# A change to a kernel

A Trainium2 kernel in raw Bass. Each change is traced through the code before it is run; then its result is given, and at the end why.

## The inputs

From the reference program:

~~~python
D_MODEL = 1024
BATCH = 1
SEQ = 512
DEPTH = 1
SB_HEADS = 8
SB_HEAD_DIM = 64
SB_WIDTH = SB_HEADS * SB_HEAD_DIM
SB_BLOCK = 128
POOL_WINDOWS = (2, 4, 8, 16)
POOL_GROUPS = 4
POOL_GROUP_DIM = 64
POOL_WIDTH = POOL_GROUPS * POOL_GROUP_DIM
GM_GROUPS = 4
GM_GROUP_DIM = 64
GM_WIDTH = GM_GROUPS * GM_GROUP_DIM
GM_CHUNK = 128
N_BRANCH = 3
D_FF = 4 * D_MODEL
RMS_EPS = 1e-6
IN_SIZES = (SB_WIDTH, SB_WIDTH, SB_WIDTH, POOL_WIDTH, GM_WIDTH, GM_WIDTH, N_BRANCH * D_MODEL)
D_IN = sum(IN_SIZES)
IN_SPLITS = tuple(int(s) for s in np.cumsum(IN_SIZES)[:-1])
GRID_W = 64
CTX_LEN = 256
N_MOD = 6
DIFF_HEADS = 4
DIFF_DH = 64
DIFF_VD = 2 * DIFF_DH
ATTN_WIDTH = DIFF_HEADS * DIFF_VD
HY_WIDTH = D_MODEL - ATTN_WIDTH
HY_ORDER = 2
HY_DIRS = 2
HY_EMB_DIM = 33
HY_BANDS = (HY_EMB_DIM - 1) // 2
HY_FILTER_ORDER = 64
HY_DECAY_TARGET = 1e-2
HY_FAST_DECAY_PCT = 0.3
HY_SLOW_DECAY_PCT = 1.5
Q_COLS = DIFF_HEADS * 2 * DIFF_DH
K_COLS = Q_COLS
V_COLS = ATTN_WIDTH
D_FF_2 = 2816
def setup_inputs(seed=0):
    out = dict(first_inputs(seed))
    for name, value in second_inputs(seed + 1).items():
        if name != "x":
            out[name + "_2"] = value
    return out
def setup_inputs(seed=0):
    import zlib
    import numpy as np
    out = dict(_drawn_inputs(seed))
    spreads = {}
    factors = {'gm_gain': 4.725,
     'b_spatial': 3.06,
     'ctx_2': 5.292,
     'c_ctx_2': 3.176,
     'b_mod_2': 7.126,
     'norm_mix_2': 8.0,
     'norm_ffn_2': 8.0,
     'lam_q1_2': 64.0,
     'lam_k1_2': 8.0,
     'lam_q2_2': 23.056,
     'lam_k2_2': 8.0,
     'subln_2': 40.313,
     'hy_conv_b_2': 43.025,
     'hy_b1_2': 3.642,
     'hy_b2_2': 2.741,
     'hy_freq_2': 8.0,
     'hy_norm_2': 39.978,
     'ffn_conv_b_2': 44.365,
     'final_norm_2': 2.799}
    for name, (base, spread) in spreads.items():
        noise = np.random.default_rng([zlib.crc32(name.encode()), seed]).standard_normal(out[name].shape)
        drawn = base * np.exp(spread * noise) if base else spread * noise
        out[name] = __import__('jax').numpy.asarray(drawn.astype(out[name].dtype))
    for name, factor in factors.items():
        out[name] = (out[name] * factor).astype(out[name].dtype)
    return out
~~~

## The kernel

This version passes the check below. Parts that the changes do not touch are left out, as marked.

~~~python
import numpy as np
import concourse.bass as bass
from concourse import mybir
from concourse.alu_op_type import AluOpType as ALU
from contextlib import ExitStack
F32 = mybir.dt.float32
F32R = mybir.dt.float32r
ACT = mybir.ActivationFunctionType
P = 128
S = 512
D = 1024
CHUNK = 2048
UNIT = 1024
SLOTS = 4
# ... lines 15 to 36 left out
    def wide(name, c0, n, ks, w=512):
# ... lines 38 to 62 left out
    for hf in range(2):
# ... lines 64 to 106 left out
PLAN = plan()
UNITS, AT, MODS = [], {}, []
for _j, (_kind, _blocks) in enumerate(PLAN):
# ... lines 110 to 113 left out
    for _b in _blocks:
        if _w % UNIT == 0:
            UNITS.append([_j, _w, 0])
        AT.setdefault(_b[:3], []).append((len(UNITS) - 1, _w % UNIT, _b[3]))
# ... lines 118 to 123 left out
for _u in range(NU):
    for _i, _m in enumerate(MODS):
        if _m[2] == _u:
            for _h in range(2):
                RAW_AT["mod", _i, _h] = len(RAW_AT)
    if _u not in PRE:
        RAW_AT["unit", _u, 0] = len(RAW_AT)
# ... lines 131 to 136 stand in the diff
    return AT[name, r, c][occ][0]
class Waits:
    def __init__(self, engine, signal):
        self.engine, self.find, self.past = engine, signal, {}
    def wait_ge(self, name, n):
        s, before = self.find(name)
        if n > 0 and self.past.get(s.name, 0) < before + n:
            self.past[s.name] = before + n
            self.engine.wait_ge(s, before + n)
SHARED = {"sq": (("n1", 4), ("gm", 4), ("o", 8), ("nc", 2), ("nf", 8), ("s2", 4), ("n5", 4), ("o2", 8), ("dn", 8)),
          "sx": (("n2", 4), ("n3", 4)),
          "r": (("n1", 1), ("gm", 1), ("n2", 4), ("nc", 1), ("n3", 4), ("n5", 1)),
          "v": tuple((n, 8) for n in ("no", "nf", "n4", "nl")),
# ... lines 150 to 163 stand in the diff
          "p_score": (("p_sc", 32), ("p_ds", 16)),
          "p_weight": (("p_lk", 32), ("p_dt", 16)),
          "p_value": (("p_val", 32), ("p_dv", 16)),
          "p_narrow": (("p_ff", 32), ("p_up", 44)),
          "p_wide": (("p_o", 8), ("p_fo", 16), ("p_o2", 8), ("p_dn", 16)),
          "p_subn": (("p_sub", 1), ("p_sn", 4)),
          "high": (("qk_hi", 8), ("mx_hi", 4), ("ot_hi", 4), ("ef_hi", 4), ("g_hi", 12), ("ff_hi", 32), ("qk2_hi", 8),
# ... lines 171 to 177 left out
          "v_narrow": (("ff_sq", 32), ("uc_v", 154)),
# ... lines 179 to 216 left out
def program(nc, a):
    ctx = ExitStack()
    with ctx:
        base = (nc.sbuf_base + 63) // 64 * 64
        names, sems, BANK = {}, {}, {}
# ... lines 222 to 229 left out
        def sem(name):
            return signal(name)[0]
        X = at("X", 0, [P, 4, D])
# ... lines 233 to 236 left out
        HTh, HTl = at("HTh", 16, [P, 8, S], F32R), at("HTl", 32, [P, 8, S], F32R)
# ... lines 238 to 263 left out
        XN3, XN4 = at("xn3", 168, [P, 4, S]), at("xn4", 96, [P, 4, D])
# ... lines 265 to 273 left out
        LAMT = at("lamt", 203, [P, S])
        PPT = at("pp", 205, [P, NPP])
        SMT = at("small", 206.125, [P, 160])
        SRT = at("smallring", 206.75, [P, 128])
        WPT = at("wpool", 207.25, [P, 2, 64])
        RD = at("rd", 207.25, [P, 32])
        PS = ctx.enter_context(nc.psum_tensor("PS", [P, 8, S], F32))
# ... lines 281 to 284 left out
        MOD, MODC, SILU = SMT[:, 0:48], SMT[:, 48:64], SMT[:, 64:80]
        AX, AC, AFF = SMT[:, 80:88], SMT[:, 88:96], SMT[:, 96:104]
        LAM, SUBG, LR, SUBR = SMT[:, 104:105], SMT[:, 105:106], SMT[:, 106:110], SMT[:, 110:158]
# ... lines 288 to 290 left out
        N4, NL, N5 = SRT[:, 24:48], SRT[:, 48:72], SRT[:, 72:88]
        def T(k, n=S):
            return TMP[:, k, 0:n]
        def pp(name, i=0, n=1):
            return PPT[:, PP[name][0] + i:PP[name][0] + i + n]
        def f32(x):
            return x.bitcast(F32)
        def half(x, i, n):
            return x[:, i, n * S:(n + 1) * S]
# ... lines 300 to 308 left out
        TURNED = ((slice(0, 256), slice(0, 256)), (slice(256, 512), slice(511, 255, -1)))
        SWAP = [(p + 16) % 32 for p in range(32)]
        CONV = ((0, slice(1, 256), slice(0, 255)), (2, slice(0, 255), slice(1, 256)),
                (2, slice(255, 256), slice(511, 512)), (0, slice(511, 512), slice(255, 256)),
                (0, slice(256, 511), slice(257, 512)), (2, slice(257, 512), slice(256, 511)))
# ... lines 314 to 318 left out
        def HSLOT(j):
            return j if j < AHEAD else j % 2
        def ED_READY(o, c):
            return ("ed_lp" if c % 2 else "ed_lo", 2 * o + c // 2 + 1)
        def O_READY(c):
            return ("o2_lo", c + 1) if c < 4 else ("n5_lo", c - 3)
        def NORM_LOW(k):
# ... lines 326 to 331 stand in the diff
            return (key + "_xp", (q if key == "o2" else 8 + q) + 1) if q < 6 else (key + "_xv", q - 5)
        def FO_OUT(hf, n, i):
            return 4 * n + i + 1 if hf == 0 else 8 + 2 * i + 1 if n else i + 1
        def tensor_program(engine):
            e = Waits(engine, signal)
            drained = [None] * 8
            place = {}
# ... lines 339 to 341 left out
            turns = [tuple(range(7))]
            def bank(key, s, n, among=None):
                among = among or turns[0]
                i = place.get(among, -1) + 1
                place[among] = i
                b = among[i % len(among)]
                if drained[b] is not None:
                    e.wait_ge(drained[b][0], drained[b][1])
                drained[b] = (s, n)
                BANK[key] = b
                return b
            def mm(out, l, r, start, stop):
                return nc.tensor.matmul(out, l, r, start=start, stop=stop, skip_group_check=True)
            def mm3(out, l, r, start, stop):
                i = mm(out, l[0], r[0], start, False)
                if fresh[0]:
                    fresh[0] = False
                    i.then_inc(sem("w_used"), 1)
                mm(out, l[0], r[1], False, False)
                return mm(out, l[1], r[0], False, stop)
            def tp(out, in_):
                return nc.tensor.transpose(out, in_, IDENT)
# ... lines 364 to 377 left out
            def weights(name, r, c, occ=0):
                u, o, n = AT[name, r, c][occ]
                if u != at_unit[0]:
                    assert u == at_unit[0] + 1
                    flush(mods_before(u))
                    at_unit[0] = u
                    fresh[0] = u > 0
                    s, n_low = lows(u)
                    e.wait_ge(s, n_low)
                k = u % SLOTS
                return WH[k][:, o:o + n], WL[k][:, o:o + n]
            def held(name, r, c):
# ... lines 390 to 402 left out
            def turn_x(k):
# ... lines 404 to 407 left out
                m.then_inc(sem("p_n1"), 1)
# ... lines 409 to 411 left out
            def feature_group(key, s, n, c, ready, done):
                b = bank(key, s, n, RING6)
                for k in KT:
                    if key == ("proj", 0) and k < 4:
                        turn_x(k + 4)
                    e.wait_ge(ready, k + 1)
                    m = mm3(PS[:, b, :], weights("w_in", k * P, c), HT(k), k == 0, k == 7)
                m.then_inc(sem(done), 1)
            def token_step(key, k, c, w, done):
                wk = weights("w_in", k * P, c)
                for i in range(4):
                    h, l = HT(k)
                    m = mm3(PS[:, BANK[key, i], :w], (h[:, i * P:(i + 1) * P], l[:, i * P:(i + 1) * P]), wk, k == 0, k == 7)
                    if k == 7:
                        m.then_inc(sem(done), 1)
# ... lines 427 to 563 left out
            for m in range(EARLY, 8):
                q = m - EARLY
                for g in range(3):
                    b = bank(("gate", q, g), "g_sig", 3 * q + g + 1)
                    for k in KT:
                        i = mm3(PS[:, b, :], weights("w_in", k * P, 2304 + g * D + m * P), HT(k), k == 0, k == 7)
                    i.then_inc(sem("p_gate"), 1)
                for g, (name, ks, o) in enumerate((("w_br_sb", 4, 0), ("w_br_pool", 2, 4), ("w_br_gm", 2, 6))):
                    b = bank(("branch", q, g), "g_mul", 3 * q + g + 1)
                    for k in range(ks):
                        i = mm3(PS[:, b, :], weights(name, k * P, m * P), OT(o + k), k == 0, k == ks - 1)
                    i.then_inc(sem("p_br"), 1)
            def wide(n, key, s, count, name, ks, x, done, ready=None, between=None):
                bs = [bank((key, 4 * n + i), s, count(i)) for i in range(4)]
                for j, k in enumerate(ks):
                    if between:
                        between(j)
                    wk = weights(name, k * P, n * S)
                    if ready:
                        e.wait_ge(*ready(j))
                    h, l = x(j)
                    for i in range(4):
                        m = mm3(PS[:, bs[i], :], (h[:, i * P:(i + 1) * P], l[:, i * P:(i + 1) * P]), wk, j == 0,
# ... lines 587 to 593 stand in the diff
                        bs.append(bank((key, 4 * n + i), s, count(i), among))
                    h, l = x(j)
                    m = mm3(PS[:, bs[i], :], (h[:, i * P:(i + 1) * P], l[:, i * P:(i + 1) * P]), wk, j == 0, j == last)
                    if j == last:
                        m.then_inc(sem(done), 1)
                for j in range(head):
                    wk = weights(name, ks[j] * P, n * S)
                    if ready:
                        e.wait_ge(*ready(j))
                    for i in range(4):
                        step(i, j, wk)
                for i in range(4):
                    for j in range(head, last + 1):
                        take = weights if i == 3 or (i == 0 and j == head) else held
# ... lines 608 to 613 stand in the diff
            for n, half_of in ((0, wide), (1, rows)):
                half_of(n, "out", "o_sq", lambda i: 4 * n + i + 1, "w_out", KT, lambda k: tile(MTh, MTl, k), "p_o", mt_ready)
            def spectrum(o, part):
                q = 2 * o + part
                e.wait_ge(f"d_tab{part}", 32 * (o + 1))
                if part:
                    among = first_part(o)
                else:
                    among = tuple(BANK["out" if o == 0 else ("fo", 1), i] for i in range(1, 5))
                for f in range(2):
                    bank(("spec", q, f, 0), "sp_d", 8 * o + 4 * part + 2 * f + 2, among)
                    bank(("spec", q, f, 1), "sp_q", 4 * o + 2 * part + f + 1, among)
                for k in range(4):
                    w = weights((o, part, k), 0, 0)
                    for f in range(2):
                        c = k * 256 + f * P
                        t = TAB[o][part]
                        i = mm3(PS[:, BANK["spec", q, f, k // 2], :], (t[:, 0, c:c + P], t[:, 1, c:c + P]), w,
# ... lines 632 to 639 left out
            def shifted_out(key):
                return lambda k: (key + ("_za" if k % 2 else "_zv"), k // 2 + 1)
            def turn(key, kd, xn, ready, s, done, among=tuple(range(8))):
                for k in range(kd):
                    b = bank((key, k), *s(k), among)
                    for i in range(4):
                        e.wait_ge(ready, i + 1)
                        r = tp(PS[:, b, i * P:(i + 1) * P], xn[:, i, k * P:(k + 1) * P])
                    r.then_inc(sem(done), 1)
# ... lines 649 to 653 left out
            for hf in range(2):
# ... lines 655 to 662 left out
                def context(j):
                    if j % 3 == 2 and j < 12:
# ... lines 665 to 672 left out
                        m.then_inc(sem("p_nc"), 1)
                ffs = ("w_ff_out", range(16 * hf, 16 * hf + 16), FF, "p_fo", lambda k: ("ff_lo", 16 * hf + k + 1))
                for n in range(2):
                    if hf and n:
                        rows(n, ("fo", hf), "fo_y", lambda i: FO_OUT(hf, n, i), *ffs)
                    else:
                        wide(n, ("fo", hf), "fo_y" if hf else "fo_c", lambda i: FO_OUT(hf, n, i), *ffs,
                             between=context if hf else None)
# ... lines 681 to 689 left out
            for m in range(4):
                b = bank(("q2", m), "rp_cp", m + 1, None if m else others(1))
                for k in KT:
                    e.wait_ge(*LOW_DONE("n3", k))
# ... lines 694 to 763 left out
            RING4, ACC = (0, 1, 2, 3), (4, 5, 6, 7)
# ... lines 765 to 845 left out
            def wide2(n, banks, parts):
                for j, (x, c) in enumerate(parts):
                    wk = weights("w_out_2", c * P, n * S)
                    e.wait_ge(*O_READY(c))
                    h, l = x[0][:, c % 4, :], x[1][:, c % 4, :]
                    for i in range(4):
                        m = mm3(PS[:, banks[i], :], (h[:, i * P:(i + 1) * P], l[:, i * P:(i + 1) * P]), wk, c == 0,
                                c == 7)
                        if c == 7:
                            m.then_inc(sem("p_o2"), 1)
            O2, O3 = (O2h, O2l), (O3h, O3l)
            banks0 = [bank(("o2", i), "o2_v", i + 1, RING4) for i in range(4)]
# ... lines 858 to 885 stand in the diff
                    c0 = 0 if first_m == 0 else 8
                    (rows if first_m and n else wide)(n, ("dn", first_m), "dn_v", lambda i: c0 + 4 * n + i + 1,
                                                      "ffn_w_down_2", range(first_m, first_m + count), FF, "p_dn",
                                                      lambda k: ("ug_lo", first_m + k + 1))
        def scalar_program(engine):
            e = Waits(engine, signal)
            act = nc.scalar.activation
            done = [0]
            def weights(upto):
                while done[0] <= min(upto, NU - 1):
                    u = done[0]
                    if u not in PRE:
                        i, n = RAW_AT["unit", u, 0], UNITS[u][2]
                        e.wait_ge(f"d_raw{i % RAWS}", 16 * (i // RAWS + 1))
                        if u >= SLOTS:
                            e.wait_ge("w_used", u - SLOTS + 1)
                        act(WH[u % SLOTS][:, :n], RAW[i % RAWS][:, :n], ACT.Copy).then_inc(sem("w_hi"), 1)
                    done[0] += 1
            def tables(name):
                nc.scalar.preload_act_table_set(name)
            def root(out, sums, dim, s, count):
                e.wait_ge(s, count)
                return act(out, sums, ACT.Sqrt, scale=1.0 / dim, bias=1e-6)
            tables("sqrt_and_others")
            for i in range(4):
                e.wait_ge(f"d_x{i}", 16)
                act(Y[:, i, :], X[:, i, :], ACT.Square, accum_out=N1[:, i:i + 1]).then_inc(sem("n1_sq"), 1)
            root(N1[:, 8:12], N1[:, 0:4], D, "n1_sq", 4).then_inc(sem("n1_rt"), 1)
            e.wait_ge("d_c", 32)
            weights(0)
            for k in KT:
                if k % 4 == 0:
                    weights(k // 4)
                e.wait_ge("p_n1", k + 1)
                act(HTh[:, k, :], PS[:, BANK["n1", k], :], ACT.Copy, scale=pp("g_mix_pre", k)).then_inc(sem("n1_hi"), 1)
            act(SILU, pp("c_2", 0, 16), ACT.Silu).then_inc(sem("silu"), 1)
            def first(k):
                if k < 4:
# ... lines 924 to 926 left out
                    if k < 2:
                        act(PT[:, k, :], ps, ACT.Copy).then_inc(sem("proj_ev"), 1)
                    else:
                        act(GU[:, k - 2, :], ps, ACT.Gelu_apprx_tanh).then_inc(sem("proj_ev"), 1)
                elif k < 12:
# ... lines 932 to 939 left out
                    act(QKh[:, j, :], PS[:, BANK["qk", j], :], ACT.Copy,
                        **({"scale": 0.125} if j < 4 else {})).then_inc(sem("qk_hi"), 1)
                else:
                    weights(unit("w_in", (k - 12) * P, 1024) + SLOTS - 1)
                    if k == 19:
                        for t in range(4):
                            e.wait_ge("p_v", t + 1)
                            act(V1[:, t, :], PS[:, BANK["v", t], :], ACT.Copy).then_inc(sem("v_ev"), 1)
            def second(k):
# ... lines 949 to 951 left out
                elif k < 11:
                    i, o = divmod(k - 3, 2)
                    if o == 0:
# ... lines 955 to 957 left out
                        act(DEC[:, :], DELT[:, :], ACT.Exp, scale=pp("negt", i)).then_inc(sem("dec"), 1)
                elif k == 13:
# ... lines 960 to 963 left out
                    root(NG[:, 8:12], NG[:, 0:4], 256, "gm_sq", 4).then_inc(sem("gm_rt"), 1)
                elif k == 14:
                    tables("natural_log_exp_and_others")
                elif k >= 16:
                    q = k - 16
                    if q < 2:
                        e.wait_ge("p_mix", q + 1)
                        act(OTh[:, 4 + q, :], PS[:, BANK["mix", q], :], ACT.Copy,
                            scale=pp("pool_scale", q)).then_inc(sem("mx_hi"), 1)
                    else:
                        e.wait_ge("mx_gu", q - 1)
                        act(OTh[:, 4 + q, :], T(3 + 2 * (q - 2)), ACT.Copy).then_inc(sem("mx_hi"), 1)
                        if q == 3:
                            act(NEG[:, :, :], CST[:, 1:3, :], ACT.Copy).then_inc(sem("neg"), 1)
# ... lines 978 to 1087 left out
                act(HTh[:, k, :], PS[:, BANK["n2", k], :], ACT.Copy, scale=pp("g_ff_pre", k)).then_inc(sem("n2_hi"), 1)
# ... lines 1089 to 1123 left out
            for k in KT:
# ... lines 1125 to 1127 left out
                act(ZC[:, k, :], PS[:, BANK["nc", k // 2], k % 2 * 256:k % 2 * 256 + 256], ACT.Identity,
                    scale=AC[:, k:k + 1], bias=MODC[:, k:k + 1]).then_inc(sem("nc_za"), 1)
# ... lines 1130 to 1149 left out
            def shifted(key, kd, w, slots, gain, shift, dh):
                def close(k):
                    e.wait_ge(key + ("_za" if k % 2 else "_zv"), k // 2 + 1)
                    act(dh[:, k, :], T(slots[k % len(slots)], w), ACT.Copy).then_inc(sem(key + "_hi"), 1)
                for k in range(kd):
                    if k % 2:
                        e.wait_ge("p_" + key, k + 1)
                        if k >= len(slots):
                            e.wait_ge(*LOW_DONE(key, k - len(slots)))
                        act(T(slots[k % len(slots)], w), PS[:, BANK[key, k], :w], ACT.Identity, scale=gain[:, k:k + 1],
                            bias=shift[:, k:k + 1]).then_inc(sem(key + "_za"), 1)
                    if k > 1:
                        close(k - 2)
                for k in (kd - 2, kd - 1):
                    close(k)
# ... lines 1165 to 1178 left out
                act(dh, T(2 + r % 3), ACT.Copy, **({"scale": 0.125} if r < 4 else {})).then_inc(sem("qk2_hi"), 1)
# ... lines 1180 to 1210 left out
            def diff_values(n):
# ... lines 1212 to 1214 left out
                act(O2F[:, h, qb * P:(qb + 1) * P], PS[:, BANK["dv", n], 256:384], ACT.Copy,
                    scale=SUBG).then_inc(sem("dv_o"), 1)
# ... lines 1217 to 1233 left out
            def conv_center(j):
# ... lines 1235 to 1238 left out
                act(T(HSLOT(j)), PS[:, BANK["hy", j], :], ACT.Identity, scale=pp("hy_conv_w_2", 12 + j),
                    bias=pp("hy_conv_b_2", j)).then_inc(sem("hc_a"), 1)
            def hyena_turn(j):
                e.wait_ge("p_ht", j + 1)
                act(U[:, :, j * P:(j + 1) * P], PS[:, BANK["ht", j], :].rearrange("p (i c) -> p i c", i=4),
                    ACT.Copy).then_inc(sem("u_ev"), 1)
# ... lines 1245 to 1265 left out
            def fold(o):
                for c in range(4):
                    e.wait_ge("fd_v", 4 * o + c + 1)
                    act(EDh[:, c, :], T(2 + c), ACT.Copy).then_inc(sem("ed_hi"), 1)
            def sub_diag(h):
                e.wait_ge("sub_v", 7)
                e.wait_ge("p_sn", h)
                for i in range(4):
                    act(NDG[:, i * P:(i + 1) * P], IDENT, ACT.Copy,
                        scale=SUBR[:, 32 + 4 * h + i:33 + 4 * h + i]).then_inc(sem("sn_dg"), 1)
            def sub_high(h):
                e.wait_ge("sn_v", h + 1)
                act(O2h[:, h, :], NO2[:, :], ACT.Copy).then_inc(sem("o2_hi"), 1)
# ... lines 1279 to 1281 left out
            def spectral(n):
                for c in range(2):
# ... lines 1284 to 1286 left out
                    act(YS[n % 3][0][:, c, :], T(2 + 2 * (n % 2) + c), ACT.Copy).then_inc(sem("ys_hi"), 1)
            for o in range(2):
                for f in range(4):
                    weights(unit("dft_f", 128, f * P, o) + SLOTS - 1)
                    spectral(4 * o + f)
                    if f == 0 and o == 0:
                        e.wait_ge("sub_v", 4)
                        act(SUBR[:, 16:32], SUBR[:, 16:32], ACT.Sqrt, scale=2.0 ** -8,
                            bias=1e-6 * 2.0 ** -8).then_inc(sem("sub_rt"), 1)
# ... lines 1296 to 1311 left out
                for i in range(2):
                    e.wait_ge("p_bw", 4 * o + 4)
                    act(T(2 + 3 * i), PS[:, BANK["acc", o, 2 + i], :], ACT.Copy).then_inc(sem("ac_q"), 1)
# ... lines 1315 to 1324 left out
            engine.dma_start(X[:, :, :], a["xs"].rearrange("(t p) d -> p t d", p=P)).then_inc(sem("d_xb"), 16)
            for i in range(4):
                e.wait_ge(*Z_READY(1, i))
                act(XN3[:, i, :], U[:, i, 0:512], ACT.Square, accum_out=N5[:, i:i + 1]).then_inc(sem("n5_sq"), 1)
            root(N5[:, 8:12], N5[:, 0:4], 512, "n5_sq", 4).then_inc(sem("n5_rt"), 1)
            weights(unit("w_out_2", 3 * P, 0) + SLOTS - 1)
            for k in range(4):
                e.wait_ge("p_n5", k + 1)
                act(O3h[:, k, :], PS[:, BANK["n5", k], :], ACT.Copy, scale=pp("hy_norm_2", k)).then_inc(sem("n5_hi"), 1)
            def square_o2(i, n):
# ... lines 1335 to 1352 stand in the diff
                    e.wait_ge("p_up", 2 * m + 1)
                    e.wait_ge("ug_lo", m - 3)
                    z = T(m % 4)
                    act(z, PS[:, BANK["up", m, 0], :], ACT.Identity, scale=pp("ffn_conv_w_2", 22 + m),
                        bias=pp("ffn_conv_b_2", m)).then_inc(sem("up_a"), 1)
                    e.wait_ge("uc_v", 7 * m + 6)
                    act(z, z, ACT.Gelu).then_inc(sem("up_g"), 1)
                    e.wait_ge("uc_v", 7 * m + 7)
                    if first_m:
                        e.wait_ge("p_dn", 8)
                    act(FFh[:, m - first_m, :], z, ACT.Copy).then_inc(sem("ug_hi"), 1)
                if first_m:
                    tables("sqrt_and_others")
                for n in range(2):
                    weights(unit("ffn_w_down_2", (first_m + count - 1) * P, n * S) + SLOTS - 1)
                    for i in range(4 if first_m else 0):
# ... lines 1369 to 1372 left out
                        if n:
                            root(NL[:, 16 + i:17 + i], NL[:, 8 + i:9 + i], D, "nl_v", 2 * i + 1).then_inc(sem("nl_rt"), 1)
        def vector_program(engine):
            e = Waits(engine, signal)
            tt, ts, stt = nc.vector.tensor_tensor, nc.vector.tensor_scalar, nc.vector.scalar_tensor_tensor
            low, summed, added = [0], [0], [0]
            def accumulate(i, h):
# ... lines 1380 to 1392 left out
                for k in range(4 * h, 4 * h + 4):
                    for o, part in enumerate(parts):
                        acc, c = ACCM[:, part, :], SILU[:, 8 * o + k:8 * o + k + 1]
                        if k == 0:
                            ts(acc, r[:, k % 4, :], c, None, ALU.mult).then_inc(sem("mod_acc"), 1)
                        else:
                            e.wait_ge("mod_acc", n0 + (k - 1) * len(parts) + o + 1)
                            stt(acc, r[:, k % 4, :], c, acc, ALU.mult, ALU.add).then_inc(sem("mod_acc"), 1)
            def close_mod(i):
                _, m, _ = MODS[i]
                bias = pp("b_mod_2", 2 * m, 2)
                e.wait_ge("mod_mm", i + 1)
                tt(MOD[:, 2 * m:2 * m + 2], PS[:, 7, 0:2], bias, ALU.add).then_inc(sem("mod_add"), 1)
                if m < 8:
                    tt(MODC[:, 2 * m:2 * m + 2], PS[:, 7, 2:4], bias, ALU.add).then_inc(sem("mod_add"), 1)
            def weights(upto):
                while low[0] <= min(upto, NU - 1):
                    u = low[0]
                    begun = summed[0] < len(MODS) and MODS[summed[0]][2] == u
                    if begun:
                        accumulate(summed[0], 0)
                    if u not in POOL_LOW and u not in PRE:
                        n, k = UNITS[u][2], u % SLOTS
                        e.wait_ge("w_hi", highs(u))
                        tt(WL[k][:, :n], RAW[RAW_AT["unit", u, 0] % RAWS][:, :n], f32(WH[k][:, :n]),
                           ALU.subtract).then_inc(sem("lo_dve"), 1)
                    if begun:
                        accumulate(summed[0], 1)
                        summed[0] += 1
                    while added[0] < summed[0] and MOD_UNIT[added[0]] + SLOTS - 1 <= u:
                        close_mod(added[0])
                        added[0] += 1
                    low[0] += 1
# ... lines 1426 to 1428 left out
            for i in range(4):
                ts(Y[:, i, :], X[:, i, :], N1[:, 12 + i:13 + i], None, ALU.mult).then_inc(sem("n1_xn"), 1)
            e.wait_ge("d_c", 32)
            for k in KT:
# ... lines 1433 to 1435 left out
                stt(HTl[:, k, :], PS[:, BANK["n1", k], :], pp("g_mix_pre", k), f32(HTh[:, k, :]), ALU.mult,
                    ALU.subtract).then_inc(sem("n1_lo"), 1)
            def first(k):
                if k < 4:
                    weights(unit("w_in", 0, 1536 + k * P) + SLOTS - 1)
                elif k < 12:
# ... lines 1442 to 1446 left out
                    if j < 4:
                        stt(QKl[:, j, :], PS[:, BANK["qk", j], :], 0.125, f32(QKh[:, j, :]), ALU.mult,
                            ALU.subtract).then_inc(sem("qk_lo"), 1)
# ... lines 1450 to 1589 left out
            def total(r, i, s, sq):
                e.wait_ge(sq, 4 + i + 1)
                tt(r[:, 8 + i:9 + i], r[:, 2 * i:2 * i + 1], r[:, 2 * i + 1:2 * i + 2], ALU.add).then_inc(sem(s), 1)
            def factor(r, i, s, rt):
                e.wait_ge(rt, i + 1)
                nc.vector.reciprocal(r[:, 20 + i:21 + i], r[:, 16 + i:17 + i]).then_inc(sem(s), 1)
                e.wait_ge(s, 2 * i + 2)
# ... lines 1597 to 1694 left out
            def shifted(key, kd, w, slots, gain, shift, dh, dl):
                def close(k):
                    if k % 4 != 1:
                        e.wait_ge(key + "_hi", k + 1)
                        tt(dl[:, k, :], T(slots[k % len(slots)], w), f32(dh[:, k, :]),
                           ALU.subtract).then_inc(sem(key + "_lo"), 1)
                for k in range(kd):
                    if k % 2 == 0:
                        e.wait_ge("p_" + key, k + 1)
                        e.wait_ge("ax", 2 if key == "n3" else 3)
                        if k >= len(slots):
                            e.wait_ge(*LOW_DONE(key, k - len(slots)))
                        ts(T(slots[k % len(slots)], w), PS[:, BANK[key, k], :w], gain[:, k:k + 1], shift[:, k:k + 1],
                           ALU.mult, ALU.add).then_inc(sem(key + "_zv"), 1)
                    if key == "n3" and k == 2:
                        spectrum(1, 0)
                    if key == "n3" and k == 6:
                        e.wait_ge("nc_lp", 2)
                    if k > 1:
                        close(k - 2)
                for k in (kd - 2, kd - 1):
                    close(k)
# ... lines 1717 to 1765 left out
            lp = LAMT[:, 256:384].rearrange("p (i c) -> p i c", i=2)
# ... lines 1767 to 1840 left out
            def spectral(n):
# ... lines 1842 to 1852 left out
                tt(T(k0), T(k0), T(6), ALU.subtract).then_inc(sem("pr_v"), 1)
                e.wait_ge("pr_v", 6 * n + 4)
                tt(T(k2), T(k2), T(7), ALU.add).then_inc(sem("pr_v"), 1)
# ... lines 1856 to 1865 left out
            ts(fits, q, 2.0 ** 100, 0.0625, ALU.is_lt, ALU.mult).then_inc(sem("sub_v"), 1)
            ts(r, q, 2.0 ** 100, 2.0 ** 21, ALU.min, ALU.mult).then_inc(sem("sub_v"), 1)
# ... lines 1868 to 1903 left out
            for i in range(4):
                ts(XN3[:, i, :], U[:, i, 0:512], N5[:, 12 + i:13 + i], None, ALU.mult).then_inc(sem("n5_xn"), 1)
            weights(unit("w_out_2", 3 * P, 0) + SLOTS - 1)
            for k in range(4):
                e.wait_ge("n5_hi", k + 1)
                stt(O3l[:, k, :], PS[:, BANK["n5", k], :], pp("hy_norm_2", k), f32(O3h[:, k, :]), ALU.mult,
                    ALU.subtract).then_inc(sem("n5_lo"), 1)
            def out_2(i, n):
                q = 4 * n + i
                x = half(X, i, n)
                e.wait_ge("p_o2", q + 1)
                e.wait_ge("spr_ev", 4)
                if q >= 4:
                    e.wait_ge(*X_READY("o2", q - 4))
                tt(T(q % 4), PS[:, BANK["o2", q], :], BC[1][:, n * S:(n + 1) * S], ALU.mult).then_inc(sem("o2_v"), 1)
                if q >= 6:
# ... lines 1920 to 1925 stand in the diff
            u = TAIL["w_out_2"]
# ... lines 1927 to 1938 stand in the diff
                    weights(unit("ffn_w_up_2", 0, m * P) + SLOTS - 1)
                    e.wait_ge("up_a", m + 1)
                    for i, (w, do, di) in enumerate(CONV):
                        e.wait_ge("uc_v", 7 * m + i)
                        stt(z[:, do], ps[:, di], pp("ffn_conv_w_2", 22 * w + m), z[:, do], ALU.mult,
                            ALU.add).then_inc(sem("uc_v"), 1)
                    weights(unit("ffn_w_up_2", 0, 2816 + m * P) + SLOTS - 1)
                    e.wait_ge("up_g", m + 1)
                    e.wait_ge("p_up", 2 * m + 2)
                    tt(z, z, PS[:, BANK["up", m, 1], :], ALU.mult).then_inc(sem("uc_v"), 1)
                for n in range(2):
                    weights(unit("ffn_w_down_2", (first_m + count - 1) * P, n * S) + SLOTS - 1)
                    for i in range(4):
                        q = 4 * n + i
                        c = (8 if first_m else 0) + q
                        x = half(X, i, n)
# ... lines 1955 to 1959 left out
                        if first_m and q >= 6:
                            e.wait_ge("dn_v", c + 1)
                            tt(x, x, T(4 + q % 4), ALU.add).then_inc(sem("dn_xv"), 1)
# ... lines 1963 to 1968 left out
        def gpsimd_program(engine):
# ... lines 1970 to 1972 left out
            def weights(upto):
                while low[0] <= min(upto, NU - 1):
                    u = low[0]
                    if u in POOL_LOW:
                        n, k = UNITS[u][2], u % SLOTS
                        e.wait_ge("w_hi", highs(u))
                        tt(WL[k][:, :n], RAW[RAW_AT["unit", u, 0] % RAWS][:, :n], f32(WH[k][:, :n]),
                           ALU.subtract).then_inc(sem("lo_pool"), 1)
                    if u in PRE:
                        load_pre(u)
                    low[0] += 1
# ... lines 1984 to 2011 left out
            def grow(dst, src, pr, j, sh):
                e.wait_ge("pg", grown[0])
                tt(dst[pr, j, sh:], src[pr, j, sh:], src[pr, j, :S - sh], ALU.add).then_inc(sem("pg"), 1)
# ... lines 2015 to 2053 left out
            for m in range(EARLY):
# ... lines 2055 to 2057 left out
                tt(BC[m][:, S:], EG[3 * m + 1], EG[3 * m + 2], ALU.add).then_inc(sem("eg_add"), 1)
            for q in range(6):
                x = [T(3 * (q % 2) + g) for g in range(3)]
                e.wait_ge("g_mul", 3 * q + 2)
                tt(x[0], x[0], x[1], ALU.add).then_inc(sem("g_add"), 1)
                e.wait_ge("g_mul", 3 * q + 3)
                e.wait_ge("g_add", 2 * q + 1)
                tt(x[0], x[0], x[2], ALU.add).then_inc(sem("g_add"), 1)
# ... lines 2066 to 2070 left out
            for q in range(32):
                e.wait_ge("ff_hi", q + 1)
                tt(FFl[:, q % 16, :], T(2 + q % 2), f32(FFh[:, q % 16, :]), ALU.subtract).then_inc(sem("ff_lo"), 1)
# ... lines 2074 to 2080 left out
            for i in range(0, 8, 4):
                e.wait_ge("nc_hi", i // 4 + 1)
                tt(HCl[:, i:i + 4, :], ZC[:, i:i + 4, :], f32(HCh[:, i:i + 4, :]), ALU.subtract).then_inc(sem("nc_lp"), 1)
                weights(unit((1, 1, i // 2), 0, 0))
            for k in (1, 5):
                e.wait_ge("n3_hi", k + 1)
                tt(HTl[:, k, :], T((5, 6, 7, 4)[k % 4]), f32(HTh[:, k, :]), ALU.subtract).then_inc(sem("n3_lp"), 1)
            for part in range(2):
                put_spectrum(1, part)
            for r in range(8):
# ... lines 2091 to 2096 left out
                tt(x, x, T(r % 2), ALU.add).then_inc(sem("rp_add"), 1)
            def fold(o):
                for c in (1, 3):
                    e.wait_ge("ed_hi", 4 * o + c + 1)
                    tt(EDl[:, c, :], T(2 + c), f32(EDh[:, c, :]), ALU.subtract).then_inc(sem("ed_lp"), 1)
            def sub_low(h):
                e.wait_ge("o2_hi", h + 1)
                tt(O2l[:, h, :], NO2[:, :], f32(O2h[:, h, :]), ALU.subtract).then_inc(sem("o2_lo"), 1)
# ... lines 2105 to 2107 left out
            for o in range(2):
                for f in range(4):
                    n = 4 * o + f
                    weights(unit("dft_f", 128, f * P, o) + SLOTS - 1)
                    for c in range(2):
                        e.wait_ge("ys_hi", 2 * n + c + 1)
                        tt(YS[n % 3][1][:, c, :], T(2 + 2 * (n % 2) + c), f32(YS[n % 3][0][:, c, :]),
                           ALU.subtract).then_inc(sem("ys_lo"), 1)
# ... lines 2116 to 2126 left out
                    fold(1)
                    weights(unit("w_in_2", 0, 1536 + 9 * P) + SLOTS - 1)
                    weights(unit("w_in_2", 0, 1536 + 10 * P) + SLOTS - 1)
                    sub_low(2)
            weights(unit("w_out_2", 3 * P, 0) + SLOTS - 1)
            for q in range(6):
                x = half(X, q % 4, q // 4)
# ... lines 2134 to 2142 stand in the diff
                    tt(FFl[:, m - first_m, :], T(m % 4), f32(FFh[:, m - first_m, :]), ALU.subtract).then_inc(sem("ug_lo"), 1)
                for q in range(6 if first_m else 8):
                    x = half(X, q % 4, q // 4)
                    c = (8 if first_m else 0) + q
                    e.wait_ge("dn_v", c + 1)
                    e.wait_ge("n4_xn", 4)
                    e.wait_ge("o2_xv", 2)
                    e.wait_ge("dn_xp", c - 7)
                    tt(x, x, T(4 + q % 4), ALU.add).then_inc(sem("dn_xp"), 1)
        def sync_program(engine):
            e = Waits(engine, signal)
            loaded = [0]
            def load():
# ... lines 2156 to 2166 left out
                if PLAN[j][0] == "taps":
                    order, odd, _ = PLAN[j][1][0][0]
                    for k in (0, 1, 6, 7):
                        e.wait_ge(f"d_tap{k}", 64)
                    engine.dma_start(RAW[r][:, :].rearrange("p (t c) -> p t c", t=2),
                                     a["taps"][order, odd, :, o // S:o // S + 2, :]).then_inc(sem(f"d_raw{r}"), 16)
# ... lines 2173 to 2175 left out
            def weights(upto):
                while loaded[0] < len(LOADS):
                    kind, x, _ = LOADS[loaded[0] - RAWS]
                    if (x if kind == "unit" else MODS[x][2]) > upto:
                        return
                    load()
            for i in range(4):
                engine.dma_start(X[:, i, :], a["x"][i * P:(i + 1) * P, :]).then_inc(sem(f"d_x{i}"), 16)
# ... lines 2184 to 2193 left out
            e.wait_ge("p_n1", 8)
# ... lines 2195 to 2215 left out
            for m in range(EARLY, 8):
                if m == EARLY + 1:
# ... lines 2218 to 2221 left out
                    engine.dma_start(X[:, :, :], a["xc"].rearrange("(t p) d -> p t d", p=P)).then_inc(sem("d_xa"), 16)
# ... lines 2223 to 2280 left out
def constants():
# ... lines 2282 to 2303 left out
    lo, hi = np.log(1e-2) / 0.3, np.log(1e-2) / 1.5
# ... lines 2305 to 2325 left out
def kernel(**inputs):
# ... lines 2327 to 2375 left out
    args["kd"] = nc.dram_tensor("kd", [2, 4, P, 2, S], F32, kind="Internal").ap()
# ... lines 2377 to 2382 left out
~~~

## The check

Each version is built for the chip and then run in the instruction-level simulator with its race detector on. The run must end, and the outputs must be finite and agree with the reference within bounds. A version can fail by a data race, a semaphore race, a deadlock, NaN or inf, wrong values, a read of memory that it has not written, or a refusal by the build. The simulator fills memory that was never written with NaN and refuses most reads of bytes that still belong to an earlier tile.

## Change 1, to the kernel above

~~~diff
--- before.py
+++ after.py
@@ -131,6 +131,7 @@
 LOADS = list(RAW_AT)
 POOL_LOW = [u for u in range(NU) if u not in PRE and (
     AT["w_in_2", 0, 1536][0][0] + SLOTS - 1 <= u < AT["w_out_2", 0, 0][0][0] + SLOTS - 1
+    or any(u == AT["ffn_w_up_2", 0, c][0][0] for c in (0, 2816))
     or any(u == AT[(o, e, k), 0, 0][0][0] for o, e, k in ((0, 0, 2), (0, 1, 0), (0, 1, 2), (1, 1, 0), (1, 1, 2))))]
 KT = range(8)
 def unit(name, r, c, occ=0):
@@ -150,14 +151,14 @@
           "rt": (("n1", 1), ("gm", 1), ("no", 4), ("nc", 1), ("nf", 4), ("n5", 1), ("n4", 4), ("nl", 4)),
           "rx": (("n2", 4), ("n3", 4)),
           "xn": (("n1", 4), ("n2", 4), ("nc", 2), ("n3", 4), ("n5", 4), ("n4", 4)),
-          "hi": (("n1", 8), ("n2", 8), ("nc", 2), ("n3", 8), ("n5", 4), ("n4", 8)),
-          "lo": (("n1", 8), ("n2", 8), ("n3", 6), ("n5", 4), ("n4", 6)),
-          "lp": tuple((n, 2) for n in ("nc", "n3", "n4")),
-          "zv": tuple((n, 4) for n in ("n3", "n4")),
-          "za": (("nc", 8), ("n3", 4), ("n4", 4))}
+          "hi": (("n1", 8), ("n2", 8), ("nc", 2), ("n3", 8), ("n5", 4), ("n4", 16)),
+          "lo": (("n1", 8), ("n2", 8), ("n3", 6), ("n5", 4), ("n4", 12)),
+          "lp": (("nc", 2), ("n3", 2), ("n4", 4)),
+          "zv": (("n3", 4), ("n4", 8)),
+          "za": (("nc", 8), ("n3", 4), ("n4", 8))}
 BEFORE_IT = {f"{n}_{kind}": (kind, sum(k for _, k in names[:i]))
              for kind, names in SHARED.items() for i, (n, _) in enumerate(names)}
-CHAINS = {"p_turn": (("p_n1", 8), ("p_n2", 8), ("p_nc", 4), ("p_n3", 8), ("p_n5", 4), ("p_n4", 8)),
+CHAINS = {"p_turn": (("p_n1", 8), ("p_n2", 8), ("p_nc", 4), ("p_n3", 8), ("p_n5", 4), ("p_n4", 16)),
           "p_first": (("p_proj", 4), ("p_gmv", 4), ("p_qk", 8), ("p_v", 4)),
           "p_side": (("p_filt", 3), ("p_tap", 16), ("p_mix", 4)),
           "p_early": (("p_eg", 6), ("p_eb", 4), ("p_ef", 2)),
@@ -326,6 +327,12 @@
             return k // 4 + 1 if k % 4 == 1 else k + 1 - (k + 2) // 4
         def LOW_DONE(key, k):
             return key + ("_lp" if k % 4 == 1 else "_lo"), NORM_LOW(k)
+        def LOW_HALF(k, hf):
+            return ("n4_lp", 2 * hf + k // 4 + 1) if k % 4 == 1 else ("n4_lo", 6 * hf + k + 1 - (k + 2) // 4)
+        def Z_HALF(k, hf):
+            return "n4_za" if k % 4 > 1 else "n4_zv", 4 * hf + 2 * (k // 4) + k % 2 + 1
+        def HALF(hf):
+            return slice(256 * hf, 256 * hf + 256)
         def Z_READY(o, t):
             return ("z_p", o + 1) if t == 2 else ("z_v", 3 * o + {0: 1, 1: 2, 3: 3}[t])
         def X_READY(key, q):
@@ -587,7 +594,7 @@
                                 j == len(ks) - 1)
                         if j == len(ks) - 1:
                             m.then_inc(sem(done), 1)
-            def rows(n, key, s, count, name, ks, x, done, ready=None, among=None):
+            def rows(n, key, s, count, name, ks, x, done, ready=None, among=None, between=None):
                 bs, last, head = [], len(ks) - 1, len(ks) - 8
                 def step(i, j, wk):
                     if j == 0:
@@ -608,6 +615,8 @@
                         wk = take(name, ks[j] * P, n * S)
                         if ready:
                             e.wait_ge(*ready(j))
+                        if between:
+                            between(i, j)
                         step(i, j, wk)
             def mt_ready(k):
                 return ("ef_v", 4 * k + 4) if k < EARLY else ("g_lo", 2 * (k - 1))
@@ -858,28 +867,39 @@
             wide2(0, banks0, [(O2, c) for c in range(4)])
             turn("n5", 4, XN3, "n5_xn", split_out("n5"), "p_n5", ACC)
             wide2(0, banks0, [(O3, c) for c in range(4, 8)])
+            def turn_n4(hf, tiles):
+                for k in KT:
+                    if k % 2 == 0 and tiles[0] == 2 * hf:
+                        bank(("n4", hf, k // 2), *Z_HALF(k + 1, hf), RING4 if hf == 0 else tuple(BANK["o2", 4 + i] for i in range(4)))
+                    for i in tiles:
+                        e.wait_ge("n4_xn", i + 1)
+                        c = 256 * (k % 2) + P * (i % 2)
+                        m = tp(PS[:, BANK["n4", hf, k // 2], c:c + P], XN4[:, i, k * P:(k + 1) * P])
+                    if tiles[-1] == 2 * hf + 1:
+                        m.then_inc(sem("p_n4"), 1)
             rows(1, "o2", "o2_v", lambda i: 4 + i + 1, "w_out_2", KT, lambda c: tile(*(O2 if c < 4 else O3), c % 4), "p_o2",
-                 among=tuple(BANK["n5", k] for k in range(4)))
-            def turn_n4(k, tiles):
-                for i in tiles:
-                    e.wait_ge("n4_xn", i + 1)
-                    m = tp(PS[:, BANK["n4", k], i * P:(i + 1) * P], XN4[:, i, k * P:(k + 1) * P])
-                return m
-            order = tuple(BANK["o2", i] for i in range(8))
-            for k in range(7):
-                bank(("n4", k), *shifted_out("n4")(k), order)
-                turn_n4(k, (0, 1, 2))
-            for k in range(7):
-                turn_n4(k, (3,)).then_inc(sem("p_n4"), 1)
-            bank(("n4", 7), *shifted_out("n4")(7), order)
-            turn_n4(7, range(4)).then_inc(sem("p_n4"), 1)
+                 among=tuple(BANK["n5", k] for k in range(4)), between=lambda i, j: turn_n4(0, (0, 1)) if (i, j) == (3, 1) else None)
+            for q in range(2):
+                bank(("up", 0, q), "uc_v", 6 + q, RING4)
+            for hf in range(2):
+                for q in range(2):
+                    for k in KT:
+                        if (hf, q, k) == (0, 1, 2):
+                            turn_n4(1, (3,))
+                        e.wait_ge(*LOW_HALF(k, hf))
+                        wk = (weights if hf or (q, k) == (0, 0) else held)("ffn_w_up_2", k * P, 2816 * q)
+                        c = HALF(hf)
+                        i = mm3(PS[:, BANK["up", 0, q], c], wk, (HTh[:, k, c], HTl[:, k, c]), k == 0, k == 7)
+                    if hf:
+                        i.then_inc(sem("p_up"), 1)
+                    if hf == 0 and q == 0:
+                        turn_n4(1, (2,))
+            turns[0] = tuple(x for x in range(8) if x not in (BANK["up", 0, 0], BANK["up", 0, 1])) + (BANK["up", 0, 0], BANK["up", 0, 1])
             for first_m, count in ((0, 12), (12, 10)):
                 for m in range(first_m, first_m + count):
-                    for q in range(2):
+                    for q in range(2 if m else 0):
                         b = bank(("up", m, q), "uc_v", 7 * m + (6 if q == 0 else 7))
                         for k in KT:
-                            if m == 0:
-                                e.wait_ge(*LOW_DONE("n4", k))
                             i = mm3(PS[:, b, :], weights("ffn_w_up_2", k * P, 2816 * q + m * P), HT(k), k == 0, k == 7)
                         i.then_inc(sem("p_up"), 1)
                 for n in range(2):
@@ -1335,18 +1355,37 @@
                 q = 4 * n + i
                 e.wait_ge(*X_READY("o2", q))
                 e.wait_ge("o2_sq", q - 3)
-                act(T(4 + q % 4), half(X, i, n), ACT.Square,
+                act(XN3[:, q % 4, :], half(X, i, n), ACT.Square,
                     accum_out=N4[:, 2 * i + n:2 * i + n + 1]).then_inc(sem("o2_sq"), 1)
+            def shifted_half(hf):
+                c = HALF(hf)
+                def close(k):
+                    e.wait_ge(*Z_HALF(k, hf))
+                    act(HTh[:, k, c], T(4 + k % 4)[:, c], ACT.Copy).then_inc(sem("n4_hi"), 1)
+                for k in KT:
+                    if k % 4 > 1:
+                        e.wait_ge("p_n4", 8 * hf + k + 1)
+                        if k >= 4:
+                            e.wait_ge(*LOW_HALF(k - 4, hf))
+                        act(T(4 + k % 4)[:, c], PS[:, BANK["n4", hf, k // 2], HALF(k % 2)], ACT.Identity,
+                            scale=AFF[:, k:k + 1], bias=MOD[:, 24 + k:25 + k]).then_inc(sem("n4_za"), 1)
+                    if k > 1:
+                        close(k - 2)
+                for k in (6, 7):
+                    close(k)
             u = TAIL["w_out_2"]
             weights(u + SLOTS - 1)
             for i in range(4):
                 square_o2(i, 0)
             for i in range(4):
                 square_o2(i, 1)
-                root(N4[:, 16 + i:17 + i], N4[:, 8 + i:9 + i], D, "n4_v", 2 * i + 1).then_inc(sem("n4_rt"), 1)
                 if i == 2:
+                    weights(u + SLOTS)
+                    shifted_half(0)
                     weights(u + SLOTS + 1)
-            shifted("n4", 8, S, (4, 5, 6, 7), AFF, MOD[:, 24:32], HTh)
+                for t in ((0,), (1,), (), (2, 3))[i]:
+                    root(N4[:, 16 + t:17 + t], N4[:, 8 + t:9 + t], D, "n4_v", 2 * t + 1).then_inc(sem("n4_rt"), 1)
+            shifted_half(1)
             for first_m, count in ((0, 12), (12, 10)):
                 for m in range(first_m, first_m + count):
                     weights(unit("ffn_w_up_2", 0, 2816 + m * P) + SLOTS - 1)
@@ -1920,6 +1959,25 @@
                     e.wait_ge("o2_v", q + 1)
                     e.wait_ge("d_xb", 16)
                     tt(x, x, T(q % 4), ALU.add).then_inc(sem("o2_xv"), 1)
+            def shifted_half(hf):
+                c = HALF(hf)
+                def close(k):
+                    if k % 4 == 1:
+                        return
+                    e.wait_ge("n4_hi", 8 * hf + k + 1)
+                    tt(HTl[:, k, c], T(4 + k % 4)[:, c], f32(HTh[:, k, c]), ALU.subtract).then_inc(sem("n4_lo"), 1)
+                for k in KT:
+                    if k % 4 < 2:
+                        e.wait_ge("p_n4", 8 * hf + k + 1)
+                        e.wait_ge("ax", 3)
+                        if k >= 4:
+                            e.wait_ge(*LOW_HALF(k - 4, hf))
+                        ts(T(4 + k % 4)[:, c], PS[:, BANK["n4", hf, k // 2], HALF(k % 2)], AFF[:, k:k + 1],
+                           MOD[:, 24 + k:25 + k], ALU.mult, ALU.add).then_inc(sem("n4_zv"), 1)
+                    if k > 1:
+                        close(k - 2)
+                for k in (6, 7):
+                    close(k)
             weights(unit("w_out_2", 7 * P, 0) + SLOTS - 1)
             for i in range(4):
                 out_2(i, 0)
@@ -1927,12 +1985,13 @@
             weights(u + SLOTS - 1)
             for i in range(4):
                 out_2(i, 1)
-                total(N4, i, "n4_v", "o2_sq")
-                factor(N4, i, "n4_v", "n4_rt")
-                ts(XN4[:, i, :], X[:, i, :], N4[:, 20 + i:21 + i], None, ALU.mult).then_inc(sem("n4_xn"), 1)
                 if i == 2:
-                    weights(u + SLOTS)
-            shifted("n4", 8, S, (4, 5, 6, 7), AFF, MOD[:, 24:32], HTh, HTl)
+                    shifted_half(0)
+                for t in ((0,), (1,), (), (2, 3))[i]:
+                    total(N4, t, "n4_v", "o2_sq")
+                    factor(N4, t, "n4_v", "n4_rt")
+                    ts(XN4[:, t, :], X[:, t, :], N4[:, 20 + t:21 + t], None, ALU.mult).then_inc(sem("n4_xn"), 1)
+            shifted_half(1)
             for first_m, count in ((0, 12), (12, 10)):
                 for m in range(first_m, first_m + count):
                     z, ps = T(m % 4), PS[:, BANK["up", m, 0], :]
@@ -2134,9 +2193,13 @@
                 e.wait_ge("o2_v", q + 1)
                 e.wait_ge("d_xb", 16)
                 tt(x, x, T(q % 4), ALU.add).then_inc(sem("o2_xp"), 1)
-            for k in (1, 5):
-                e.wait_ge("n4_hi", k + 1)
-                tt(HTl[:, k, :], T(4 + k % 4), f32(HTh[:, k, :]), ALU.subtract).then_inc(sem("n4_lp"), 1)
+            for hf in range(2):
+                for k in (1, 5):
+                    c = HALF(hf)
+                    e.wait_ge("n4_hi", 8 * hf + k + 1)
+                    tt(HTl[:, k, c], T(5)[:, c], f32(HTh[:, k, c]), ALU.subtract).then_inc(sem("n4_lp"), 1)
+                    if hf == 0:
+                        weights(unit("ffn_w_up_2", 0, 2816 * (k // 4)))
             for first_m, count in ((0, 12), (12, 10)):
                 for m in range(first_m, first_m + count):
                     e.wait_ge("ug_hi", m + 1)
~~~

### Trace

1. Hunks in order.
- POOL_LOW: the units holding `ffn_w_up_2` (0,0) and (0,2816) move their low part from VectorE to GpSimd.
- SHARED/CHAINS: n4 counts doubled: hi 16, lo 12, lp 4, zv 8, za 8, p_n4 16.
- New helpers LOW_HALF, Z_HALF, HALF.
- `rows` gains `between(i, j)`.
- Tensor: `turn_n4(hf, tiles)` packs two k per bank; ("up",0,q) is computed in column halves; `turns[0]` is set to the 8 banks with the two ("up",0,q) banks last.
- Scalar: `square_o2` writes XN3 in place of T(4+q%4); new `shifted_half`; roots reordered.
- Vector: `shifted_half`; total/factor/XN4 reordered; `weights(u + SLOTS)` removed.
- GpSimd: n4_lp per half, with two `weights` calls.

2. Counts. p_n4: one increment per k in `turn_n4(0,(0,1))` and per k in `turn_n4(1,(3,))`, 16 in all; `turn_n4(1,(2,))` gives none. n4_zv: k=0,1,4,5; Z_HALF gives 1,2,3,4 (hf 0) and 5..8. n4_za: k=2,3,6,7 gives the same numbers. n4_lo: k=0,2,3,4,6,7 gives 1..6, and 7..12 for hf 1. n4_lp: k=1,5 gives 1,2 then 3,4. All agree with the tables.

3. Bank release for n4. `Z_HALF(k+1, hf)` is recorded. Bank k//2 holds k and k+1: k=0,1 and 4,5 are read by VectorE, k=2,3 and 6,7 by ScalarE, so each bank has one reader engine and the later read is the recorded one.

4. Does a reader overlap a TensorE write in the same n4 bank? In hf 0, p_n4 = k+1 fires after the transposes of k, which write columns 0..255 (k even). VectorE for k=0 waits `p_n4 >= 1` and reads `PS[:, BANK["n4",0,0], HALF(0)]`. TensorE goes straight on to k=1 and writes columns 256..511 of the same bank, with only n4_xn waits already met. ScalarE for k=2 waits p_n4 >= 3 and reads bank 1, columns 0..255; k=3 is written to columns 256..511. The `p_n4` wait does not order the read of k against the write of k+1. The Trainium skill, page "PSUM — Partial Sum Buffer", states that two engines on one bank × quadrant collide even on disjoint columns, and that guarding goes by bank, not address. All 128 partitions are involved. In hf 1 the same holds: VectorE waits p_n4 >= 9, then reads columns 0..255 of bank ("n4",1,0) while the k=1 transpose of tile 3 writes columns 384..511. This is an unordered TensorE write and VectorE read in one bank. Whether the detector tracks banks or bytes is not printed; the check names bank conflicts among data races.

5. Timing of step 4: is the reader already waiting? VectorE reaches `shifted_half(0)` after `out_2(2,1)`, which needs p_o2 = 7, given at the end of row i=2. TensorE then does step(3,0) and `turn_n4(0,(0,1))` at (3,1). Before that `out_2(2,1)` (q=6) waits d_xb and adds. VectorE is then blocked on p_n4 >= 1 and starts as soon as k=0 completes, while k=1 is in flight. The overlap is likely in time as well as unordered.

6. Deadlock in the o2 tail? `turn_n4(0,..)` needs n4_xn 1,2: VectorE produces t=0 after `out_2(0,1)` and t=1 after `out_2(1,1)`, needing ScalarE `square_o2(0,1)`, root 0, `square_o2(1,1)`, root 1. Those need o2_xp 5,6 from GpSimd, from p_o2 5,6, already issued. RING4 banks were drained by o2_v 1..4. ScalarE at i=2: `square_o2(2,1)` waits o2_xv 1, which VectorE gives before `shifted_half(0)`. `close(0)` on ScalarE waits n4_zv 1; VectorE k=4 waits n4_lo 1, its own close(0) at k=2, which waits n4_hi 1. ScalarE order: za k=2, close 0, za 3, close 1, close 2, close 3, k=6 waits n4_lo 2 (VectorE close(2) at k=4, after its ts at k=4), close 4 and so on. VectorE k=5 waits n4_lp 1 from GpSimd, after n4_hi 2. GpSimd has finished its six o2 adds by then. No cycle among these.

7. Weight waits inside the chain. ScalarE calls `weights(u + SLOTS)` before `shifted_half(0)`; that waits w_used u+1, given by TensorE under `fresh`, as counted by `fresh[0] = u > 0`: the w_used value n is reached on the first `mm3` after `weights` first takes unit n. With u = TAIL["w_out_2"], whose definition is left out, the passing code placed `weights(u+SLOTS+1)` at i=2 before root 3, so TAIL lies early enough. GpSimd's `weights(unit(up,0,0))` after n4_lp 1 waits w_hi of that unit; ScalarE must have issued it by `weights(u+SLOTS)`, before `shifted_half(0)`, or n4_lp 2 is late, which blocks only TensorE and hf 1, not ScalarE's hf 0. The second call needs `weights(u+SLOTS+1)`, issued after `shifted_half(0)`. The unit numbers are left out.

8. Accumulation in ("up",0,q). Order: hf 0 q 0, hf 0 q 1, hf 1 q 0, hf 1 q 1. Each group completes its eight k before another `start` in its bank. The hf 1 start clears bits over the bank but not data, so the finished hf 0 columns survive. The interleaved `turn_n4(1,..)` writes the o2 4..7 banks (ACC), not RING4. Readers wait p_up after hf 1. The up banks come from RING4: eight earlier picks (o2 and n4, plus earlier use of the ring) give banks whose drain is n4_zv 2 and n4_za 2 or the corresponding pair; `bank` waits for these. Closed.

9. `weights` and `held` order. The take is `weights` for (0,0,0) and all hf 1, `held` otherwise. For hf 0 q 1, `held` is used on (k, 2816); whether `held` waits for that unit's low part is in lines left out. In hf 1 `weights` on (0,0) needs `u == at_unit`, or the assert `u == at_unit[0] + 1` fails; this holds if `held` does not advance at_unit, as `rows` suggests. w_used is then given in order.

10. T slots. `square_o2` now writes XN3, last read by the n5 transposes; it waits X_READY, which follows p_o2, after those transposes complete in TensorE order. XN3 is [P,4,512], matching the half row. T(4..7) in `shifted_half` were scratch of `square_o2` only here; hf 0 and hf 1 use disjoint columns. HTh/HTl columns of hf 1 are disjoint from those TensorE reads for hf 0. T(4+k%4) reuse at k≥4 waits LOW_HALF(k-4), which follows n4_hi. Whether XN3 at 168 overlaps something live is not printed.

11. `total` for t=2,3 at i=3 waits o2_sq 7,8; ScalarE root t=2 waits n4_v 5, given by total(2); factor counts 2t+2 remain consistent. No cycle.

12. Forecast. Counts and wait chains close, and unit placement rests on unprinted lines. The one fault shown by printed lines is step 4: `e.wait_ge("p_n4", 8 * hf + k + 1)` releases a read of half a bank while TensorE writes the other half for k+1. It should be met first at VectorE's k=0 read in `shifted_half(0)`, as a PSUM bank conflict. A pass follows only if the detector judges by bytes.

Verdict before the run: it fails with a data race (chance of passing: 38 in 100).

### Result

The version failed with a data race.

~~~text
PsumBankConflict: PSUM bank conflict (core 0): DVE READ(PS) and the earlier PE WRITE(PS) both use PSUM bank 1, partitions 0-31, and nothing orders them: the earlier instruction is PE instruction #5134 and engine DVE is only synchronized with PE instructions through #5132.
Prior Instruction I-6029 :  PE Matmult out=[dt.float32@PS_set+896:[[4096, 128], [1, 128]]] in=[dt.float32@cst_1_130_set:[[512, 128], [1, 128]], dt.float32@xn4_1_122_set+1152:[[4096, 128], [1, 128]]] start_tensor_calc=True stop_tensor_calc=True is_transpose=True tile_size=(128, 128) tile_position=(0, 0)  update:S[s_p_turn]++1
Current Instruction I-12321 : DVE TensorScalarPtr wait:S[s_ax]>=3 out=[dt.float32@TMP_1_127_set+2048:[[4096, 128], [1, 256]]] in=[dt.float32@PS_set+512:[[4096, 128], [1, 256]], dt.float32@small_1_135_set+96:[[160, 128], [1, 1]], dt.float32@small_1_135_set+24:[[160, 128], [1, 1]]] op0=AluOpType.mult reverse0=False op1=AluOpType.add reverse1=False apply_transpose=False is_tensor_scalar_addr=False is_scalar_tensor_tensor=False is_tensor_tensor_scan=False negate_second_output=False  update:S[s_zv]++1
~~~

## Trying a fix

Step 4 found it. PE #5134 is the k=1, tile 1 transpose (`PS_set+896`, `xn4+1152`). DVE's k=0 read (`PS_set+512`) knows PE only through #5132, the end of k=0. Both readers, in both halves, must wait for their pair's odd-k count.

~~~diff
--- before.py
+++ after.py
@@ -1365,5 +1365,5 @@
                 for k in KT:
                     if k % 4 > 1:
-                        e.wait_ge("p_n4", 8 * hf + k + 1)
+                        e.wait_ge("p_n4", 8 * hf + k // 2 * 2 + 2)
                         if k >= 4:
                             e.wait_ge(*LOW_HALF(k - 4, hf))
@@ -1969,5 +1969,5 @@
                 for k in KT:
                     if k % 4 < 2:
-                        e.wait_ge("p_n4", 8 * hf + k + 1)
+                        e.wait_ge("p_n4", 8 * hf + k // 2 * 2 + 2)
                         e.wait_ge("ax", 3)
                         if k >= 4:
~~~

Waits become 2, 4, 6, 8 in half 0 and 10, 12, 14, 16 in half 1, so both transposes of a bank precede either read. No cycle is added: the four pairs of a half take four different banks, and none waits for another pair's reader. Counts stay within 16. The remaining risk is a second fault behind the first, likely in `held`, unit release or memory overlap, all resting on left-out lines. Chance of passing: 76 in 100.

The patched version passed the check.

The check passed, and the patch cures the fault: every read of an n4 bank now follows all four transposes into it. The "both transposes of a bank" above is a miscount: a bank takes two k of two tiles each. That gives up the overlap of an even k's read with the next k's transposes. "none waits for another pair's reader" holds within a half only: half 1 also waits for `o2_v` 8, which VectorE posts after its half 0 reads. ScalarE's hunk was not tested alone. Whether the `w_used` wait in its `weights(u + SLOTS)` already ordered its half 0 reads after those transposes rests on left-out lines (`TAIL`, `held`). Nothing ran on a chip.

## Why change 1 failed

The Trainium skill, "PSUM — Partial Sum Buffer", gives the rule: two engines must be ordered per bank × quadrant, even on disjoint columns. The earlier kernel was safe because it gave each k its own bank and posted `p_n4` on that bank's last transpose.

By that page, an overlap on a chip raises `PSUM_COLLISION` and can corrupt the read (not run).

The trace in hindsight. The forecast was right: step 4 decided it and step 12 ranked it first. One detail in step 4 is false: it says that "the check names bank conflicts among data races", but the check as printed lists a data race and names no bank conflict. Its "bank 1" for ScalarE at k=2 is step 3's index k//2, that is ("n4",0,1), and not a PSUM bank number: the message puts ("n4",0,0) in PSUM bank 1, so ("n4",0,1), the next RING4 pick, is PSUM bank 2.

The result settles the doubt of steps 4 and 12: for two engines' accesses to PSUM, the detector judges by bank and quadrant, not bytes. Step 5's overlap in time was a guess; the message reports only missing order. Steps 7, 9 and 10 rested on left-out lines (`TAIL`, `held`, what lies near XN3). The patched version keeps those lines, which clears them in the simulator alone.

To carry over. When a change packs several TensorE results into one PSUM bank, check that each VectorE or ScalarE access is ordered, before or after, against every TensorE write into the same bank and quadrant. A count posted by the last write into the columns being read does not order the read against a later write to other columns there.
